# Modulation of the K-projection inputs moved ahead of its tiles through a schedule table, and the adaLN multiply-accumulate stream re-paced

A Trainium2 kernel in raw Bass, reviewed for correctness before it was run.

## The reference

~~~python
import jax
import jax.numpy as jnp
from jax import lax
import numpy as np
D_MODEL = 2048
BATCH = 1
SEQ = 256
DEPTH = 1
GRID_W = 64
CTX_LEN = 256
HEAD_DIM = 128
N_Q_HEADS = 16
N_KV_HEADS = 4
Q_PER_KV = N_Q_HEADS // N_KV_HEADS
ATTN_WIDTH = N_Q_HEADS * HEAD_DIM
KV_WIDTH = N_KV_HEADS * HEAD_DIM
N_FOURIER_GROUPS = 4
FOURIER_GROUP_DIM = 256
FOURIER_WIDTH = N_FOURIER_GROUPS * FOURIER_GROUP_DIM
N_BRANCHES = 2
Q_END = ATTN_WIDTH
K_END = Q_END + KV_WIDTH
V_END = K_END + KV_WIDTH
F_END = V_END + FOURIER_WIDTH
IN_WIDTH = F_END + N_BRANCHES * D_MODEL
D_FF = 4 * D_MODEL
N_MOD = 6
Q_BLOCK = 128
ROPE_THETA = 10000.0
ROPE_AXIS_PAIRS = HEAD_DIM // 4
EPS = 1e-6
kernel_name = 'hybrid_gqa_fnet_adaln_prefix_block'
def rmsnorm(x, g):
    xf = x.astype(jnp.float32)
    xf = xf * lax.rsqrt(jnp.mean(xf * xf, axis=-1, keepdims=True) + EPS)
    return (xf * g.astype(jnp.float32)).astype(x.dtype)
def modulate(h, shift, scale):
    return h * (1 + scale) + shift
def axial_rope_tables(rows):
    inv = 1.0 / (ROPE_THETA ** (jnp.arange(ROPE_AXIS_PAIRS, dtype=jnp.float32) / ROPE_AXIS_PAIRS))
    row_ang = jnp.arange(rows, dtype=jnp.float32)[:, None] * inv
    col_ang = jnp.arange(GRID_W, dtype=jnp.float32)[:, None] * inv
    ang = jnp.concatenate([
        jnp.broadcast_to(row_ang[:, None, :], (rows, GRID_W, ROPE_AXIS_PAIRS)),
        jnp.broadcast_to(col_ang[None, :, :], (rows, GRID_W, ROPE_AXIS_PAIRS))], axis=-1)
    ang = ang.reshape(rows * GRID_W, 2 * ROPE_AXIS_PAIRS)
    return jnp.cos(ang), jnp.sin(ang)
def apply_rope(x, cos, sin):
    xf = x.astype(jnp.float32).reshape(x.shape[:-1] + (HEAD_DIM // 2, 2))
    x1, x2 = xf[..., 0], xf[..., 1]
    c = cos[None, :, None, :]
    s = sin[None, :, None, :]
    out = jnp.stack([x1 * c - x2 * s, x1 * s + x2 * c], axis=-1)
    return out.reshape(x.shape).astype(x.dtype)
def heads(t, n_heads):
    return t.reshape(t.shape[0], t.shape[1], n_heads, HEAD_DIM)
def block_attention(q, k, v):
    b, n = q.shape[0], q.shape[1]
    nblk = n // Q_BLOCK
    qb = q.reshape(b, nblk, Q_BLOCK, N_KV_HEADS, Q_PER_KV, HEAD_DIM).transpose(1, 0, 2, 3, 4, 5)
    scale = HEAD_DIM ** -0.5
    def one_block(q_blk):
        s = jnp.einsum('bqhgd,bkhd->bhgqk', q_blk, k).astype(jnp.float32) * scale
        p = jax.nn.softmax(s, axis=-1).astype(v.dtype)
        return jnp.einsum('bhgqk,bkhd->bqhgd', p, v)
    o = lax.map(one_block, qb)
    return o.transpose(1, 0, 2, 3, 4, 5).reshape(b, n, ATTN_WIDTH)
def fourier_mix(u):
    b, n = u.shape[0], u.shape[1]
    ug = u.astype(jnp.float32).reshape(b, n, N_FOURIER_GROUPS, FOURIER_GROUP_DIM)
    f = jnp.fft.fft2(ug, axes=(1, 3), norm='ortho').real
    return f.reshape(b, n, FOURIER_WIDTH).astype(u.dtype)
def merge_branches(attn_o, four_in, gate_logits, w_attn_o, w_fourier, w_out):
    a = attn_o @ w_attn_o
    f = fourier_mix(four_in) @ w_fourier
    g_a, g_f = jnp.split(gate_logits, N_BRANCHES, axis=-1)
    return (jax.nn.sigmoid(g_a) * a + jax.nn.sigmoid(g_f) * f) @ w_out
def sq_relu_mlp(h, w1, w2):
    return jnp.square(jax.nn.relu(h @ w1)) @ w2
def setup_inputs(seed: int = 0) -> dict:
    key = jax.random.key(seed)
    ks = jax.random.split(key, 17)
    def nrm(k, shape, scale):
        return jax.random.normal(k, shape, dtype=jnp.float32) * scale
    return {
        'x': nrm(ks[0], (BATCH, SEQ, D_MODEL), 1.0),
        'c': nrm(ks[1], (BATCH, D_MODEL), 1.0),
        'ctx': nrm(ks[2], (BATCH, CTX_LEN, D_MODEL), 1.0),
        'c_ctx': nrm(ks[3], (D_MODEL,), 1.0),
        'w_ada': nrm(ks[4], (DEPTH, D_MODEL, N_MOD * D_MODEL), 0.5 * D_MODEL ** -0.5),
        'b_ada': nrm(ks[5], (DEPTH, N_MOD * D_MODEL), 0.02),
        'norm1_g': 1.0 + nrm(ks[6], (DEPTH, D_MODEL), 0.02),
        'w_in': nrm(ks[7], (DEPTH, D_MODEL, IN_WIDTH), D_MODEL ** -0.5),
        'q_norm_g': 1.0 + nrm(ks[8], (DEPTH, HEAD_DIM), 0.02),
        'k_norm_g': 1.0 + nrm(ks[9], (DEPTH, HEAD_DIM), 0.02),
        'w_attn_o': nrm(ks[10], (DEPTH, ATTN_WIDTH, D_MODEL), ATTN_WIDTH ** -0.5),
        'w_fourier': nrm(ks[11], (DEPTH, FOURIER_WIDTH, D_MODEL), FOURIER_WIDTH ** -0.5),
        'w_out': nrm(ks[12], (DEPTH, D_MODEL, D_MODEL), D_MODEL ** -0.5),
        'norm2_g': 1.0 + nrm(ks[13], (DEPTH, D_MODEL), 0.02),
        'w1': nrm(ks[14], (DEPTH, D_MODEL, D_FF), D_MODEL ** -0.5),
        'w2': nrm(ks[15], (DEPTH, D_FF, D_MODEL), D_FF ** -0.5),
        'final_norm_g': 1.0 + nrm(ks[16], (D_MODEL,), 0.02),
    }
def reference(x, c, ctx, c_ctx, w_ada, b_ada, norm1_g, w_in, q_norm_g, k_norm_g,
              w_attn_o, w_fourier, w_out, norm2_g, w1, w2, final_norm_g):
    n_lat = x.shape[1]
    ROWS = n_lat // GRID_W
    cos, sin = axial_rope_tables(ROWS)
    xc = ctx
    for l in range(DEPTH):
        need_ctx_out = l < DEPTH - 1
        w_in_l = w_in[l]
        mod = jax.nn.silu(c) @ w_ada[l] + b_ada[l]
        mod_c = jax.nn.silu(c_ctx) @ w_ada[l] + b_ada[l]
        sh1, sc1, g1, sh2, sc2, g2 = jnp.split(mod[:, None, :], N_MOD, axis=-1)
        csh1, csc1, cg1, csh2, csc2, cg2 = jnp.split(mod_c, N_MOD, axis=-1)
        h = modulate(rmsnorm(x, norm1_g[l]), sh1, sc1)
        hc = modulate(rmsnorm(xc, norm1_g[l]), csh1, csc1)
        p = h @ w_in_l
        q = apply_rope(rmsnorm(heads(p[..., :Q_END], N_Q_HEADS), q_norm_g[l]), cos, sin)
        k = apply_rope(rmsnorm(heads(p[..., Q_END:K_END], N_KV_HEADS), k_norm_g[l]), cos, sin)
        v = heads(p[..., K_END:V_END], N_KV_HEADS)
        kc = rmsnorm(heads(hc @ w_in_l[:, Q_END:K_END], N_KV_HEADS), k_norm_g[l])
        vc = heads(hc @ w_in_l[:, K_END:V_END], N_KV_HEADS)
        k_all = jnp.concatenate([k, kc], axis=1)
        v_all = jnp.concatenate([v, vc], axis=1)
        o = block_attention(q, k_all, v_all)
        y = merge_branches(o, p[..., V_END:F_END], p[..., F_END:], w_attn_o[l], w_fourier[l], w_out[l])
        if need_ctx_out:
            qc = rmsnorm(heads(hc @ w_in_l[:, :Q_END], N_Q_HEADS), q_norm_g[l])
            pcr = hc @ w_in_l[:, V_END:]
            oc = block_attention(qc, kc, vc)
            yc = merge_branches(oc, pcr[..., :FOURIER_WIDTH], pcr[..., FOURIER_WIDTH:],
                                w_attn_o[l], w_fourier[l], w_out[l])
            xc = xc + cg1 * yc
            hc2 = modulate(rmsnorm(xc, norm2_g[l]), csh2, csc2)
            xc = xc + cg2 * sq_relu_mlp(hc2, w1[l], w2[l])
        x = x + g1 * y
        h2 = modulate(rmsnorm(x, norm2_g[l]), sh2, sc2)
        x = x + g2 * sq_relu_mlp(h2, w1[l], w2[l])
    return rmsnorm(x, final_norm_g)
_drawn_inputs = setup_inputs
def setup_inputs(seed=0):
    import zlib
    import numpy as np
    out = dict(_drawn_inputs(seed))
    spreads = {}
    factors = {'ctx': 6.324,
     'norm1_g': 8.0,
     'q_norm_g': 8.0,
     'k_norm_g': 8.0,
     'norm2_g': 5.904,
     'final_norm_g': 2.914}
    for name, (base, spread) in spreads.items():
        noise = np.random.default_rng([zlib.crc32(name.encode()), seed]).standard_normal(out[name].shape)
        drawn = base * np.exp(spread * noise) if base else spread * noise
        out[name] = jnp.asarray(drawn.astype(out[name].dtype))
    for name, factor in factors.items():
        out[name] = (out[name] * factor).astype(out[name].dtype)
    return out
~~~

## The kernel before

This version passed the check below.

Parts that the change does not touch are left out, as marked.

~~~python
from contextlib import ExitStack
import numpy as np
import concourse.bass as bass
from concourse import mybir
F32 = mybir.dt.float32
F32R = mybir.dt.float32r
ALU = mybir.AluOpType
ACT = mybir.ActivationFunctionType
AX = mybir.AxisListType
P = 128
D = 2048
T = 256
TB = T // P
KT = D // P
HD = 128
NH = 16
NKV = 4
QPK = NH // NKV
DFF = 4 * D
FW = 1024
FG = 256
NC = 1024
HC = 512
EPS = 1e-6
SCALE = HD ** -0.5
K0, V0, FO0, GA0, GF0 = 2048, 2560, 3072, 4096, 6144
RAW = 8
SPL = 4
AHEAD = 2
CHUNKS = [("K", 8), ("V", 8), ("F", 16), ("Q0", 16), ("Q1", 16), ("GA0", 16), ("GA1", 16),
          ("GF0", 16), ("GF1", 16), ("A0", 16), ("B0", 8), ("A1", 16), ("B1", 8), ("O0", 16), ("O1", 16)]
CI = {name: i for i, (name, _) in enumerate(CHUNKS)}
MODS = ["S0", "C0", "S1", "C1"]
MOD_BANKS = {"S0": (0, 1), "C0": (2, 3), "S1": (4, 7), "C1": (4, 7)}
K_AMONG = {("S1", 9): 1, ("S1", 15): 1}
TILES, _k = [], 0
for _name in MODS:
    for _n in range(KT):
        TILES.append((_name, _n))
        for _ in range(K_AMONG.get((_name, _n), 0)):
            TILES.append(("K", _k))
            _k += 1
MODS_END = len(TILES)
for _name, _n in CHUNKS:
    TILES += [(_name, k) for k in range(_k if _name == "K" else 0, _n)]
LAST = {name: m for m, (name, _) in enumerate(TILES)}
FIRST = {name: TILES.index((name, 0)) for name in LAST}
M1 = len(TILES)
N1 = DFF // NC
M2 = M1 + N1 * KT
N2 = DFF // P * (D // NC)
CI1 = len(CHUNKS)
ADA_COLS = [6, 7, 8, 9, 4, 5, 10, 11]
STREAM = []
ADA_AT = {}
ADA_END = {}
_units, _n = 0.0, 0
for _m, (_name, _k) in enumerate(TILES):
    STREAM.append(("M", _m, 0))
    _units += 0.0 if _m < MODS_END else 2.0 if _name in "KV" else 1.0
    ADA_AT[_m] = []
    while _n < 128 and _n < _units * 0.6:
        ADA_AT[_m].append(_n)
        STREAM.append(("A", _n // KT, _n % KT))
        if _n % KT == KT - 1:
            ADA_END[_m] = _n // KT
        _n += 1
assert _n == 128
S1 = len(STREAM)
STREAM_AT = {("M", m): i for i, (kind, m, _) in enumerate(STREAM) if kind == "M"}
SQX = {8 + 2 * n: n for n in range(4)}
XN = {16 + n: n for n in range(4)}
TAB_K = 21
MOD_COLS = {LAST[name] + (2 if p < 3 else 1): p for p, name in enumerate(MODS)}
XTR = {22 + 2 * n: (("x", "c")[n % 2], n // 2) for n in range(16)}
FOUR1 = {FIRST["Q0"] + 1 + d: d for d in range(8)}
FOUR2 = {FIRST["Q0"] + 9 + g: g for g in range(4)}
KTR = {FIRST["V"] + 6 + t: t for t in range(4)}
ROPE_Q = {FIRST[f"Q{c}"] + 17 + g: (c, g) for c in range(2) for g in range(4)}
QTR = {FIRST[f"Q{c}"] + 19 + g: (c, g) for c in range(2) for g in range(4)}
UNITS = NH * TB
SLOT0 = FIRST["Q1"] + 8
SLOTS = {SLOT0 + 2 * u: u for u in range(UNITS + 3)}
OH = {SLOT0 + 2 * UNITS + 1 + g: g for g in range(4)}
OL = {SLOT0 + 2 * (UNITS + 2) + g: g for g in range(4)}
MTR = {FIRST["B0"] + 10 + g: (0, g) for g in range(4)} | {FIRST["O0"] + 1 + g: (1, g) for g in range(4)}
XS_NOW = 3
G1_LOAD, G2_LOAD, X_LOAD = FIRST["Q0"] + 24, FIRST["A0"] + 4, FIRST["A1"] + 20
ADA_SUM = {m + 1: jc for m, jc in ADA_END.items()}
ADA_SUM = {min(m, M1 - 1): jc for m, jc in ADA_SUM.items()}
MISC = [("vec", 0)]
for _m in range(M1):
    if _m in MOD_COLS:
        MISC.append(("mod", MOD_COLS[_m]))
    if _m in XTR:
        MISC.append(XTR[_m])
    if _m in ADA_SUM:
        MISC += [("ada", ADA_SUM[_m], h) for h in range(1 if ADA_SUM[_m] < 4 else 2)]
    if _m in KTR:
        MISC.append(("k", KTR[_m]))
    if _m in FOUR1:
        MISC.append(("four1", FOUR1[_m]))
    if _m in FOUR2:
        MISC.append(("four2", FOUR2[_m]))
    if _m in QTR:
        MISC.append(("q", QTR[_m]))
    if _m in MTR:
        MISC.append(("m", MTR[_m]))
MISC += [("xs", g) for g in range(8)]
MISC_AT, _uses = {}, {4: 0, 5: 0, 6: 0, 7: 0}
_busy_from = next(i for i, k in enumerate(MISC) if k == ("q", (0, 3))) + 1
_busy_to = next(i for i, k in enumerate(MISC) if k == ("m", (0, 0)))
_turn = 0
for _i, _key in enumerate(MISC):
    if _key[0] in ("vec", "mod", "x", "c"):
        _b = (5, 6)[_i % 2]
    elif _busy_from <= _i < _busy_to:
        _b = 5
    else:
        _b = (5, 6, 7)[_turn % 3]
        _turn += 1
    MISC_AT[_key] = (_b, _uses[_b])
    _uses[_b] += 1
HI = [("f", g) for g in range(4)] + [("o", g) for g in range(4)]
HI += [("m", k) for k in MTR.values()] + [("xs", k) for k in range(KT)]
HI_AT = {key: i + 1 for i, key in enumerate(HI)}
def block_program(nc, x, c, ctx_, c_ctx, w_ada, b_ada, norm1_g, w_in, q_norm_g, k_norm_g,
                  w_attn_o, w_fourier, w_out, norm2_g, w1, w2, final_norm_g,
                  identity, dft, rope_c, rope_s, out):
    with ExitStack() as stack:
        base = (nc.sbuf_base + 63) // 64 * 64
        where = {}
        at = base
        for region, size in [("raw", RAW * NC * 4 // 1024), ("wh", 16), ("wl", 16), ("acc", 8), ("h", 32), ("x", 16), ("c", 32),
                             ("q", 16), ("kv", 16), ("f", 16), ("p", 8), ("g1", 8)]:
            where[region] = at
# ... lines 137 to 231 left out
        bank = [stack.enter_context(nc.psum_tensor(f"bank{i}", [P, HC], F32)) for i in range(8)]
        def sem(name):
            return stack.enter_context(nc.semaphore(name))
# ... lines 235 to 303 left out
        def wait_bank(eng, ci, last, b):
            if b < 3:
                eng.wait_ge(bank_full, 3 * ci + b + 1)
            else:
                eng.wait_ge(gemm_done, last + 1)
        @block.sync
        def _(sp):
            def slot_free(s):
# ... lines 312 to 314 left out
                if kind == "M":
                    sp.wait_ge(wl_done, a + 1)
                else:
                    sp.wait_ge(mac_step, a * KT + k + 1)
            def tile_source(m):
                name, k = TILES[m]
                r = slice(k * P, (k + 1) * P)
                if name in MODS:
                    chunk = "SC".index(name[0]) * 2 + int(name[1])
                    return w_ada[r, chunk * NC:(chunk + 1) * NC]
                if name in "KV":
                    col = K0 if name == "K" else V0
                    return w_in[2 * k * P:2 * (k + 1) * P, col:col + HC].rearrange("(t p) n -> p t n", p=P)
                col0 = {"F": FO0, "Q0": 0, "Q1": NC, "GA0": GA0, "GA1": GA0 + NC, "GF0": GF0, "GF1": GF0 + NC}
# ... lines 329 to 332 left out
            for s, (kind, a, k) in enumerate(STREAM):
                if kind == "M" and a == G1_LOAD:
                    b, n = MISC_AT["four2", 3]
                    sp.wait_ge(misc_full[b], n + 1)
                    sp.dma_start(g1row[:], b_ada[2 * D:3 * D].partition_broadcast(P)).then_inc(g1_in, 16)
                if kind == "M" and a == G2_LOAD:
                    sp.wait_ge(pv_done, UNITS)
                    sp.dma_start(g2row[:], b_ada[5 * D:6 * D].partition_broadcast(P)).then_inc(g2_in, 16)
                if kind == "M" and a == X_LOAD:
                    sp.wait_ge(gemm_done, LAST["A1"] + 1)
                    sp.dma_start(x1[:], x.rearrange("(b p) n -> p b n", p=P)).then_inc(xr_in, 16)
                slot_free(s)
                if kind == "M":
                    src = tile_source(a)
                else:
                    src = w_ada[k * P:(k + 1) * P, ADA_COLS[a] * NC:(ADA_COLS[a] + 1) * NC]
                dst = raw[:, s % RAW, :]
                if kind == "M" and TILES[a][0] in "KV":
                    dst = dst.rearrange("p (t n) -> p t n", t=2)
                sp.dma_start(dst, src).then_inc(raw_full[s % RAW], 16)
            def load_w1(i, k):
                s = S1 + k
                if isinstance(i, int) and i == 0 and k < RAW:
                    slot_free(s)
                else:
                    sp.wait_ge(wl_done, i * KT + (M1 + k - RAW + 1))
                sp.dma_start(raw[:, s % RAW, :], w1[k * P:(k + 1) * P, bass.ts(i, NC)])\
# ... lines 360 to 409 left out
        def _(act):
# ... lines 411 to 434 left out
            def split_hi(m_wait, slot_wait, s, m, n_raw):
# ... lines 436 to 438 left out
                nc.scalar.activation(wh[:, m % SPL, :], raw[:, s % RAW, :], ACT.Copy).then_inc(wh_done, 1)
            def modulate_hi(k):
                act.wait_ge(gain_ready, 1 if k < 4 else 2)
                for src, dst, vv in ((xhT, hT, 0), (chT, cT, 1)):
                    misc_wait_freed(act, (("x", "c")[vv], k))
# ... lines 444 to 458 left out
            def post(m):
                name, k = TILES[m]
                if m in SQX:
                    n = SQX[m]
# ... lines 463 to 466 left out
                    nc.scalar.activation(junk_x[:], t[:, n % 2, :], ACT.Square, accum_out=ssx[:, n:n + 1])\
                        .then_inc(sqx_ready, 1)
                if name in MODS and k == KT - 1:
                    p = MODS.index(name)
                    act.wait_ge(gemm_done, m + 1)
                    if p:
# ... lines 473 to 533 left out
                if m in SLOTS:
                    u = SLOTS[m]
                    if u < UNITS:
                        h, t = divmod(u, TB)
                        col = 8 * t + h % 8
                        act.wait_ge(nb_ready, u + 1)
                        if u >= 2:
                            act.wait_ge(pt_full, u - 1)
                        nc.scalar.activation(probs[:, u % 2, :], bank[4][:], ACT.Exp, bias=nb[:, u:u + 1],
                                             scale=qs[:, h // 8, col:col + 1], accum_out=rsum[:, u:u + 1])\
                            .then_inc(exp_done, 1)
                    if 2 <= u < UNITS + 2:
                        w = u - 2
                        act.wait_ge(pt_full, w + 1)
                        if w >= 2:
                            act.wait_ge(pv_done, w - 1)
                        nc.scalar.activation(probsT[:, w % 2, :, :].rearrange("p k q -> p (k q)"), bank[6][:], ACT.Copy)\
                            .then_inc(pt_ready, 1)
                    if 3 <= u:
                        w = u - 3
                        h, t = divmod(w, TB)
                        act.wait_ge(pv_done, w + 1)
                        nc.scalar.activation(oT[:, h, t * P:(t + 1) * P], bank[7][:, 0:P], ACT.Copy)\
                            .then_inc(o_ready, 1)
                for ch in range(2):
                    if m == LAST[f"GA{ch}"]:
                        if ch == 0:
                            misc_wait_full(act, ("q", (1, 3)))
                        evacuate(f"GA{ch}", ACT.Tanh, cut(gateA, ch * NC), scale=0.5)
                    if m == LAST[f"GF{ch}"]:
                        evacuate(f"GF{ch}", ACT.Tanh, cut(gateF, ch * NC), scale=0.5)
                if m in OH:
                    g = OH[m]
                    act.wait_ge(s_done, UNITS)
                    act.wait_ge(o_ready, 8 * (g + 1))
                    nc.scalar.activation(oS[0][:, 4 * g:4 * g + 4, :], oT[:, 4 * g:4 * g + 4, :], ACT.Copy)\
                        .then_inc(hi_done, 1)
                if m in MTR:
                    ch, g = MTR[m]
                    b = misc_wait_full(act, ("m", (ch, g)))
                    f = 8 * ch + 2 * g
                    nc.scalar.activation(mT[0][:, f:f + 2, :].rearrange("p f t -> p (f t)"), b[:], ACT.Copy, scale=0.5)\
                        .then_inc(hi_done, 1)
                for ch in range(2):
                    if m == LAST[f"O{ch}"]:
                        for b in range(4):
                            n = 4 * ch + b
                            act.wait_ge(x1_ready, n + 1)
                            if n:
                                act.wait_ge(sq1_ready, n)
                            nc.scalar.activation(junk_1[:, b, :], cut(x1, ch * NC)(b), ACT.Square,
                                                 accum_out=ss1[:, b % 2, 2 * ch + b // 2:2 * ch + b // 2 + 1])\
                                .then_inc(sq1_ready, 1)
            def modulate2_hi(g):
                b = misc_wait_full(act, ("xs", g))
                for j in range(2):
                    f = 2 * g + j
                    nc.scalar.activation(h2T[0][:, f, :], b[:, j * T:(j + 1) * T], ACT.Identity,
                                         bias=mods2[:, 0, f:f + 1], scale=gain2[:, f:f + 1]).then_inc(hi_done, 1)
            for m, (name, k) in enumerate(TILES):
                if name == "K":
                    modulate_hi(k)
                s = STREAM_AT["M", m]
                split_hi(m, m - SPL + 1 if m >= SPL else None, s, m, 16 * (s // RAW + 1))
                if m >= AHEAD:
                    post(m - AHEAD)
            def hi_1(i, k):
                s = S1 + k
                split_hi(None, i * KT + (M1 + k - SPL + 1), s, k, i * (16 * KT // RAW) + 16 * (s // RAW + 1))
            def hidden(i, g):
                act.wait_ge(hT_full, i * 4 + (g + 1))
                nc.scalar.activation(hid[:, bass.ds(i * 8 + 2 * g, 2), :], bank[4 + g][:].rearrange("p (f t) -> p f t", f=2),
                                     ACT.Square).then_inc(hid_ready, 1)
            for k in range(KT):
                hi_1(0, k)
                if k < AHEAD:
                    post(M1 - AHEAD + k)
                if k == AHEAD - 1:
                    for g in range(XS_NOW):
                        modulate2_hi(g)
                if AHEAD <= k and XS_NOW + k - AHEAD < 8:
                    modulate2_hi(XS_NOW + k - AHEAD)
            with nc.scalar.Fori(1, N1) as i:
                for k in range(KT):
                    hi_1(i, k)
                    if 3 <= k < 7:
                        hidden(i - 1, k - 3)
            def hi_2(g, j):
                s = S1 + j
                if j % 4 == 0:
                    q = j // 4
                    if not (isinstance(g, int) and g == 0):
                        act.wait_ge(gemm_done, g * 8 + (M2 + j - 4))
                    nc.scalar.activation(hidS[0][:, q, :, :], hid[:, bass.ds(g * 4 + 2 * q, 2), :], ACT.Copy)\
                        .then_inc(hs_hi, 1)
                split_hi(None, g * 8 + (M2 + j - SPL + 1), s, j,
                         g * (16 * 8 // RAW) + 16 * ((s + (M2 - M1)) // RAW + 1))
            for j in range(8):
                hi_2(0, j)
                if j == 1:
                    for g in range(4):
                        hidden(N1 - 1, g)
            with nc.scalar.Fori(1, N2 // 8) as g:
                for j in range(8):
                    hi_2(g, j)
            for b in range(8):
                n, half, t = b // 4, b // 2 % 2, b % 2
                act.wait_ge(x2_ready, b + 1)
                if b:
                    act.wait_ge(sq2_ready, b)
                nc.scalar.activation(junk_2[:, b, :], x1[:, t, n * NC + half * HC:n * NC + (half + 1) * HC], ACT.Square,
                                     accum_out=ss2[:, t, 2 * n + half:2 * n + half + 1]).then_inc(sq2_ready, 1)
        @block.vector
        def _(dve):
            steps = [0]
            def then(ins):
                steps[0] += 1
                ins.then_inc(dve_step, 1)
                dve.wait_ge(dve_step, steps[0])
            dve.wait_ge(tanh_ready, 1)
            then(nc.vector.tensor_scalar(th[:], th[:], 1.0, 0.5, ALU.add, ALU.mult))
            nc.vector.tensor_tensor(cc[:].rearrange("p k v -> p v k"), th[:],
# ... lines 656 to 668 left out
            def mod_columns(p):
# ... lines 670 to 679 left out
                if kind == 1:
# ... lines 681 to 686 left out
                    ins.then_inc(gain_ready, 1)
            def modulate_lo(k):
                for vv, (src, dst) in enumerate(((xhT, hT), (chT, cT))):
                    n = 2 * k + vv
                    misc_wait_freed(dve, (("x", "c")[vv], k))
                    dve.wait_ge(gain_ready, 1 if k < 4 else 2)
                    if n >= 2:
                        dve.wait_ge(h_lo, n - 1)
# ... lines 695 to 706 left out
            def mac(j):
                jc, k = divmod(j, KT)
                s = STREAM.index(("A", jc, k))
                dve.wait_ge(raw_full[s % RAW], 16 * (s // RAW + 1))
                if k == 0:
                    if jc == 0:
                        dve.wait_ge(gemm_done, MODS_END)
                        misc_wait_full(dve, ("mod", 3))
                    if jc >= 2:
                        misc_wait_full(dve, ("ada", jc - 2, 0 if jc < 6 else 1))
                    nc.vector.tensor_scalar(acc[:, jc % 2, :], raw[:, s % RAW, :], cc[:, k, 0:1], None, ALU.mult)\
                        .then_inc(mac_step, 1)
                else:
                    dve.wait_ge(mac_step, j)
                    nc.vector.scalar_tensor_tensor(acc[:, jc % 2, :], raw[:, s % RAW, :], cc[:, k, 0:1], acc[:, jc % 2, :],
# ... lines 722 to 735 left out
            def post(m):
# ... lines 737 to 742 left out
                if m == TAB_K:
                    dve.wait_ge(rope_in, 64)
                    rope_tables(1)
                if m in MOD_COLS and MOD_COLS[m] < 3:
                    mod_columns(MOD_COLS[m])
                if m in ADA_SUM:
                    jc = ADA_SUM[m]
                    if jc < 4:
# ... lines 751 to 756 left out
                        if kind == 1:
                            misc_wait_freed(dve, ("ada", jc, 0))
                            nc.vector.scalar_tensor_tensor(gain2[:, f], mods2[:, 1, f], 1.0,
                                                           cols[:, 48 + 8 * half:56 + 8 * half], ALU.add, ALU.mult)\
                                .then_inc(g_done, 1)
                    else:
                        row, arrived = ((g1row, g1_in), (g2row, g2_in))[(jc - 4) // 2]
                        dve.wait_ge(arrived, 16)
# ... lines 765 to 770 left out
                if 0 <= t < 4:
# ... lines 772 to 775 left out
                    if t < TB:
                        then(rotate(src, dst, t, NKV))
                    else:
                        then(nc.vector.tensor_tensor(d3, s3, gq[:, 1, :].unsqueeze(1).to_broadcast([P, NKV, HD]), ALU.mult))
                    if t == 3:
# ... lines 781 to 816 left out
                            .then_inc(pn_ready, 1)
                if m in OL:
                    g = OL[m]
                    dve.wait_ge(pv_done, UNITS)
                    dve.wait_ge(hi_done, HI_AT["o", g])
                    nc.vector.tensor_tensor(oS[1][:, 4 * g:4 * g + 4, :], oT[:, 4 * g:4 * g + 4, :],
                                            oS[0][:, 4 * g:4 * g + 4, :].bitcast(F32), ALU.subtract).then_inc(ol_done, 1)
                for ch in range(2):
                    if m == LAST[f"A{ch}"]:
                        dve.wait_ge(bank_free, 4 * CI["GF1"] + 4)
                        for b in range(4):
                            wait_bank(dve, CI[f"A{ch}"], m, b)
                            part = cut(gateA, ch * NC)(b)
                            nc.vector.scalar_tensor_tensor(part, part, 1.0, bank[b][:], ALU.add, ALU.mult)\
                                .then_inc(bank_free, 1)
                    if m == LAST[f"B{ch}"]:
                        for b in range(4):
                            wait_bank(dve, CI[f"B{ch}"], m, b)
                            part = cut(gateF, ch * NC)(b)
                            nc.vector.scalar_tensor_tensor(part, part, 1.0, bank[b][:], ALU.add, ALU.mult)\
                                .then_inc(bank_free, 1)
                        for b in range(4):
                            dve.wait_ge(bank_free, 4 * CI[f"B{ch}"] + b + 1)
                            part = cut(gateA, ch * NC)(b)
                            nc.vector.tensor_tensor(part, part, cut(gateF, ch * NC)(b), ALU.add).then_inc(mid_done, 1)
                    if m == LAST[f"O{ch}"]:
                        dve.wait_ge(xr_in, 16)
                        for b in range(4):
                            n = 4 * ch + b
                            wait_bank(dve, CI[f"O{ch}"], m, b)
                            col = ch * NC + b // 2 * HC
                            if ch:
                                dve.wait_ge(x1_ready, b + 1)
                            nc.vector.tensor_tensor(scr[:, b, :], bank[b][:], g1row[:, col:col + HC], ALU.mult)\
                                .then_inc(bank_free, 1)
                            dve.wait_ge(bank_free, 4 * CI[f"O{ch}"] + b + 1)
                            part = cut(x1, ch * NC)(b)
                            nc.vector.tensor_tensor(part, part, scr[:, b, :], ALU.add).then_inc(x1_ready, 1)
                if m in MTR:
                    ch, g = MTR[m]
                    b = misc_wait_full(dve, ("m", (ch, g)))
                    dve.wait_ge(hi_done, HI_AT["m", (ch, g)])
                    f = 8 * ch + 2 * g
                    nc.vector.scalar_tensor_tensor(mT[1][:, f:f + 2, :].rearrange("p f t -> p (f t)"), b[:], 0.5,
                                                   mT[0][:, f:f + 2, :].rearrange("p f t -> p (f t)").bitcast(F32),
                                                   ALU.mult, ALU.subtract)\
                        .then_inc(misc_free[MISC_AT["m", (ch, g)][0]], 1)
            def modulate2_lo(g):
                b = misc_wait_full(dve, ("xs", g))
                dve.wait_ge(hi_done, HI_AT["xs", 2 * g + 1])
                if g >= 2:
                    misc_wait_freed(dve, ("xs", g - 2))
                for j in range(2):
                    f = 2 * g + j
                    then(nc.vector.tensor_scalar(hmod2[:, g % 2, j, :], b[:, j * T:(j + 1) * T], gain2[:, f:f + 1],
                                                 mods2[:, 0, f:f + 1], ALU.mult, ALU.add))
                nc.vector.tensor_tensor(h2T[1][:, 2 * g:2 * g + 2, :], hmod2[:, g % 2, :, :],
                                        h2T[0][:, 2 * g:2 * g + 2, :].bitcast(F32), ALU.subtract)\
                    .then_inc(misc_free[MISC_AT["xs", g][0]], 1)
            for m, (name, k) in enumerate(TILES):
                if name == "K":
                    if k == 4:
                        mod_columns(3)
                    modulate_lo(k)
                split_lo(m + 1, STREAM_AT["M", m], m)
                for j in ADA_AT[m]:
                    mac(j)
                if m >= AHEAD:
                    post(m - AHEAD)
            def lo_1(i, k):
                split_lo(i * KT + (M1 + k + 1), S1 + k, k)
            def relu(i):
                for b in range(4):
                    if b < 3:
                        dve.wait_ge(bank_full, i * 3 + (3 * CI1 + b + 1))
                    else:
                        dve.wait_ge(gemm_done, i * KT + (M1 + KT))
                    if b == 0:
                        if not (isinstance(i, int) and i == 0):
                            dve.wait_ge(hT_full, i * 4)
                    nc.vector.tensor_scalar(hs[:, b % 2, b // 2 * HC:(b // 2 + 1) * HC], bank[b][:], 0.0, None, ALU.max)\
                        .then_inc(bank_free, 1)
            for k in range(KT):
                lo_1(0, k)
                if k < AHEAD:
                    post(M1 - AHEAD + k)
                if k == AHEAD - 1:
                    dve.wait_ge(rstd_ready, 5)
                    for half in range(2):
                        for t in range(TB):
                            nc.vector.tensor_scalar(xs[:, t, half * NC:(half + 1) * NC], x1[:, t, half * NC:(half + 1) * NC],
                                                    rs1[:, t:t + 1], None, ALU.mult).then_inc(xs_ready, 1)
                    dve.wait_ge(g_done, 2)
                    for g in range(XS_NOW):
                        modulate2_lo(g)
                if AHEAD <= k and XS_NOW + k - AHEAD < 8:
                    modulate2_lo(XS_NOW + k - AHEAD)
            with nc.vector.Fori(1, N1) as i:
                for k in range(KT):
                    lo_1(i, k)
                    if k == 1:
                        relu(i - 1)
            def lo_2(g, j):
                if j % 4 == 0:
                    q = j // 4
                    dve.wait_ge(hs_hi, g * 2 + (q + 1))
                    nc.vector.tensor_tensor(hidS[1][:, q, :, :], hid[:, bass.ds(g * 4 + 2 * q, 2), :],
                                            hidS[0][:, q, :, :].bitcast(F32), ALU.subtract).then_inc(hs_lo, 1)
                split_lo(g * 8 + (M2 + j + 1), S1 + j, j)
            for j in range(8):
                lo_2(0, j)
                if j == 1:
                    relu(N1 - 1)
            with nc.vector.Fori(1, N2 // 8) as g:
                for j in range(8):
                    lo_2(g, j)
            for b in range(8):
                n, half, t = b // 4, b // 2 % 2, b % 2
                if b % 4 < 3:
                    dve.wait_ge(bank_full, 3 * (CI1 + N1) + 3 * n + b % 4 + 1)
                else:
                    dve.wait_ge(gemm_done, M2 + N2 - 1 + n)
                col = n * NC + half * HC
                then(nc.vector.tensor_tensor(scr2[:, b, :], bank[b][:], g2row[:, col:col + HC], ALU.mult))
# ... lines 941 to 948 left out
        def _(pe):
# ... lines 950 to 954 left out
            def products(b, terms, start, stop):
                for j, (a_hi, a_lo, w_hi, w_lo) in enumerate(terms):
                    first, last = start and j == 0, stop and j == len(terms) - 1
                    nc.tensor.matmul(bank[b][:], a_hi, w_hi, start=first, stop=False)
                    nc.tensor.matmul(bank[b][:], a_hi, w_lo, start=False, stop=False)
# ... lines 960 to 985 left out
            def hook(m):
# ... lines 987 to 998 left out
                if m in ADA_SUM:
                    jc = ADA_SUM[m]
                    pe.wait_ge(mac_step, KT * (jc + 1))
                    if jc < 4:
# ... lines 1003 to 1006 left out
                        ins.then_inc(full, 1)
                    else:
                        for half in range(2):
                            b, full = misc_take(("ada", jc, half))
# ... lines 1011 to 1028 left out
                if m in FOUR2:
# ... lines 1030 to 1034 left out
                    for o in range(2):
                        for e in range(2):
                            for part, tab in ((0, 0), (1, 2 * FG)):
                                ins = nc.tensor.matmul(b[:, o * T:(o + 1) * T], dft_sb[:, e, tab + o * P:tab + (o + 1) * P],
                                                       ab[:, 2 * g + e, part * T:(part + 1) * T],
                                                       start=(e == 0 and part == 0), stop=(e == 1 and part == 1))
                    ins.then_inc(full, 1)
                if m in QTR:
# ... lines 1043 to 1050 left out
                if m in SLOTS:
                    u = SLOTS[m]
                    if u == 0:
# ... lines 1054 to 1056 left out
                        for bb in (6, 7):
                            pe.wait_ge(misc_free[bb], max(n + 1 for key, (x_, n) in MISC_AT.items()
                                                          if x_ == bb and MISC.index(key) < _busy_from))
                    if u < UNITS:
                        h, t = divmod(u, TB)
                        if h % 8 == 0 and t == 0:
                            for g in range(4):
                                misc_wait_freed(pe, ("q", (h // 8, g)))
# ... lines 1065 to 1087 left out
                if m in MTR:
                    ch, g = MTR[m]
                    if ch == 0 and g == 0:
                        pe.wait_ge(o_ready, UNITS)
                    pe.wait_ge(mid_done, 4 * (ch + 1))
                    token_transposes(("m", (ch, g)), gateA, 8 * ch + 2 * g)
            for m, (name, k) in enumerate(TILES):
                last = m == LAST[name]
                if name == "K":
                    pe.wait_ge(h_lo, 2 * (k + 1))
                pe.wait_ge(wl_done, m + 1)
                if name in MODS:
                    if name == "C1" and k == 0:
                        pe.wait_ge(modrow_ready, 6)
                    for half in range(2):
                        for part in (wh, wl):
                            ins = nc.tensor.matmul(bank[MOD_BANKS[name][half]][:], cc4[:, 4 * k:4 * k + P],
                                                   part[:, m % SPL, half * HC:(half + 1) * HC],
                                                   start=(k == 0 and part is wh), stop=(k == KT - 1 and part is wl))
                    ins.then_inc(gemm_done, 1)
                elif name in "KV":
                    for t in range(4):
                        if k == 0:
                            if name == "K":
                                pe.wait_ge(modrow_ready, 4)
                            else:
                                pe.wait_ge(bank_free, 4 * CI["K"] + t + 1)
                        a = hT if t < TB else cT
                        cols_t = slice(t % 2 * P, (t % 2 + 1) * P)
                        ins = products(t, [(a[0][:, 2 * k + j, cols_t], a[1][:, 2 * k + j, cols_t],
# ... lines 1118 to 1121 left out
                        elif last:
                            ins.then_inc(bank_full, 1)
                else:
                    a = {"A": oS, "B": yT, "O": mT}.get(name[0], hT)
                    if name[0] == "A" and k % 4 == 0:
                        pe.wait_ge(ol_done, k // 4 + 1)
                    if name == "B0" and k == 0:
                        for g in range(4):
                            misc_wait_freed(pe, ("four2", g))
                    if name[0] == "O" and k % 2 == 0 and name == "O0":
                        misc_wait_freed(pe, ("m", divmod(k // 2, 4)))
                    tile_products(a, k, m % SPL, range(4), k == 0, last, 4 * CI[name] - 3 if k == 0 else None)
                hook(m)
            def xs_transposes(g):
                pe.wait_ge(xs_ready, 2 if g < 4 else 4)
                token_transposes(("xs", g), xs, 2 * g)
            for g in range(XS_NOW):
                xs_transposes(g)
            def first_product(i, k):
                pe.wait_ge(wl_done, i * KT + (M1 + k + 1))
                if isinstance(i, int) and i == 0 and k % 2 == 0:
                    misc_wait_freed(pe, ("xs", k // 2))
                tile_products(h2T, k, k % SPL, range(4), k == 0, k == KT - 1,
                              i * 4 + (4 * CI1 - 3) if k == 0 else None)
            def hidden_transposes(i, g):
                if g == 0:
                    pe.wait_ge(bank_free, i * 4 + 4 * (CI1 + 1))
                if isinstance(i, int) and i == 0:
                    if g in (1, 2, 3):
                        pe.wait_ge(misc_free[4 + g], _uses[4 + g])
                else:
                    pe.wait_ge(hid_ready, i * 4 + (g - 3))
                for n in range(4):
# ... lines 1155 to 1172 left out
            def second_product(g, j, start, stop):
# ... lines 1174 to 1176 left out
                n = j % 2
                if start and j == 0:
                    pe.wait_ge(bank_free, 4 * (CI1 + N1))
                if start and j == 1:
                    pe.wait_ge(hid_ready, 4 * N1)
                q, e = divmod(j // 2, 2)
                tile_products([hidS[0][:, q, :, :], hidS[1][:, q, :, :]], e, j % SPL, range(4 * n, 4 * n + 4),
                              start and j < 2, stop and j >= 6)
            for j in range(8):
                second_product(0, j, True, False)
# ... lines 1187 to 1208 left out
INPUTS = ["x", "c", "ctx", "c_ctx", "w_ada", "b_ada", "norm1_g", "w_in", "q_norm_g", "k_norm_g", "w_attn_o",
          "w_fourier", "w_out", "norm2_g", "w1", "w2", "final_norm_g"]
def kernel(**inputs):
# ... lines 1212 to 1215 left out
    for name in INPUTS:
        a = np.ascontiguousarray(inputs[name])
        if a.shape[0] == 1 and a.ndim > 1:
            a = a[0]
        arrays[f"in_{name}"] = a
    arrays |= {f"in_{name}": a for name, a in constants().items()}
    for name, a in arrays.items():
        args.append(nc.dram_tensor(name, a.shape, mybir.dt.from_np(a.dtype), kind="ExternalInput").ap())
    out = nc.dram_tensor("out_0", (T, D), F32, kind="ExternalOutput").ap()
# ... lines 1225 to 1228 left out
~~~

## The change

Except for k = 4, whose offset is 0, the modulated activations hT and cT are now produced a tile or two before the K tile that reads them, so TensorE no longer waits for ScalarE and VectorE at each K tile. A table `MODULATE` maps a tile index to the K step to modulate, and both engines look it up in place of testing `name == "K"`. The adaLN multiply-accumulates start two tiles later, which leaves VectorE free for this work, and run at a slightly higher rate (0.62 instead of 0.6); all 128 still fit.

~~~diff
--- before.py
+++ after.py
@@ -56,11 +56,11 @@
 ADA_END = {}
 _units, _n = 0.0, 0
 for _m, (_name, _k) in enumerate(TILES):
     STREAM.append(("M", _m, 0))
-    _units += 0.0 if _m < MODS_END else 2.0 if _name in "KV" else 1.0
+    _units += 0.0 if _m < MODS_END + 2 else 2.0 if _name in "KV" else 1.0
     ADA_AT[_m] = []
-    while _n < 128 and _n < _units * 0.6:
+    while _n < 128 and _n < _units * 0.62:
         ADA_AT[_m].append(_n)
         STREAM.append(("A", _n // KT, _n % KT))
         if _n % KT == KT - 1:
             ADA_END[_m] = _n // KT
@@ -72,8 +72,9 @@
 XN = {16 + n: n for n in range(4)}
 TAB_K = 21
 MOD_COLS = {LAST[name] + (2 if p < 3 else 1): p for p, name in enumerate(MODS)}
 XTR = {22 + 2 * n: (("x", "c")[n % 2], n // 2) for n in range(16)}
+MODULATE = {TILES.index(("K", k)) - (2 if k < 4 else 0 if k == 4 else 1): k for k in range(8)}
 FOUR1 = {FIRST["Q0"] + 1 + d: d for d in range(8)}
 FOUR2 = {FIRST["Q0"] + 9 + g: g for g in range(4)}
 KTR = {FIRST["V"] + 6 + t: t for t in range(4)}
 ROPE_Q = {FIRST[f"Q{c}"] + 17 + g: (c, g) for c in range(2) for g in range(4)}
@@ -590,10 +591,10 @@
                     f = 2 * g + j
                     nc.scalar.activation(h2T[0][:, f, :], b[:, j * T:(j + 1) * T], ACT.Identity,
                                          bias=mods2[:, 0, f:f + 1], scale=gain2[:, f:f + 1]).then_inc(hi_done, 1)
             for m, (name, k) in enumerate(TILES):
-                if name == "K":
-                    modulate_hi(k)
+                if m in MODULATE:
+                    modulate_hi(MODULATE[m])
                 s = STREAM_AT["M", m]
                 split_hi(m, m - SPL + 1 if m >= SPL else None, s, m, 16 * (s // RAW + 1))
                 if m >= AHEAD:
                     post(m - AHEAD)
@@ -873,12 +874,12 @@
                 nc.vector.tensor_tensor(h2T[1][:, 2 * g:2 * g + 2, :], hmod2[:, g % 2, :, :],
                                         h2T[0][:, 2 * g:2 * g + 2, :].bitcast(F32), ALU.subtract)\
                     .then_inc(misc_free[MISC_AT["xs", g][0]], 1)
             for m, (name, k) in enumerate(TILES):
-                if name == "K":
-                    if k == 4:
+                if m in MODULATE:
+                    if MODULATE[m] == 4:
                         mod_columns(3)
-                    modulate_lo(k)
+                    modulate_lo(MODULATE[m])
                 split_lo(m + 1, STREAM_AT["M", m], m)
                 for j in ADA_AT[m]:
                     mac(j)
                 if m >= AHEAD:
~~~

## The check

The check is the build for the chip, then a run in the instruction-level simulator with its race detector on. The run must end, and the outputs must be finite and agree with the reference within bounds. The ways it can end:

A. it passes
B. a data race: two accesses to the same memory (SBUF, PSUM or DRAM) that nothing orders, a PSUM bank conflict among them
C. a semaphore race: a wait that different increments can meet, or an increment or clear that is not ordered with a wait and can change what the wait sees
D. deadlock or hang: instructions wait on each other for ever, whether the build finds the cycle, the simulator stops, or the run times out
E. NaN or inf turns up in an output or on the way
F. wrong values: finite, but they differ from the reference by more than the check allows
G. a read of memory that was never written or still holds another tile's data, or an access out of bounds
H. the build refuses the kernel: no space, an operand or instruction that the hardware rules do not allow, or a check of the builder such as low-precision accumulation
I. the chip stops the program with an error

## The review, before the run

**Tile indices.** S0 is m 0–15 and C0 is 16–31. S1 is 32–48 with K0 at 42, and K1 follows at 49. C1 is 50–65, so `MODS_END` is 66. The remaining K steps are consecutive: K2 to K7 at 66 to 71. V is 72–79 and `M1` is 272.

**The new table (least trust).** `MODULATE` subtracts `2 if k < 4 else 0 if k == 4 else 1`:
- k = 0, 1, 2, 3 give keys 40, 47, 64, 65.
- k = 4 gives 68 − 0 = 68.
- k = 5 gives 69 − 1 = 68.
- k = 6 and 7 give 69 and 70.

Two entries share key 68. A dict comprehension keeps the later one, so the table is `{40:0, 47:1, 64:2, 65:3, 68:5, 69:6, 70:7}`. Step 4 is gone without an error.

**What depended on step 4.**
- VectorE calls `mod_columns(3)` only under `if MODULATE[m] == 4`. That is never true, and `post` excludes it with `MOD_COLS[m] < 3`.
- `mod_columns` raises `gain_ready` under `if kind == 1`, which fits the scale rows p = 1 and p = 3. With p = 3 skipped, `gain_ready` stops at 1.
- At m = 68 ScalarE enters `modulate_hi(5)`. Its first statement is `act.wait_ge(gain_ready, 1 if k < 4 else 2)`, which needs 2 and is never met.
- VectorE enters `modulate_lo(5)` at the same m and has the same wait.
- Even without that wait, n = 10 there and `dve.wait_ge(h_lo, n - 1)` needs 9. Steps 0 to 3 give `h_lo` = 8.
- TensorE at K4 (m = 68) needs `pe.wait_ge(h_lo, 2 * (k + 1))` = 10, against 8. K7 would need 16, and seven steps can give at most 14.
- The sync queue fills its raw slots and then waits in `slot_free` on `wl_done`, which VectorE no longer raises.

No engine can release another. TensorE also cannot reach a read of the unwritten `hT[:, 8:10]`, because its wait on `h_lo` comes first.

**Does anything fail earlier than m = 68?**
- Step 0 at m = 40 needs x0 and c0. Their transposes are at hooks 22 and 24, with posts two tiles later. Step 3 at 65 needs 34 and 36. Safe.
- `gain_ready` ≥ 1 comes from `mod_columns(1)`, keyed 33 and run at m = 35, before 40. Safe.
- Steps 0 to 3 use shift and scale columns 0–7, which come from S0 and C0 only. Safe.
- Early writes of hT and cT go to blocks no earlier K step reads, and steps 0 to 3 still run in order on both engines. The visible waits are unchanged. Some aliasing declarations are left out, but steps 0 and 1 already ran among the transposes before the change.
- ScalarE and VectorE use the same table before their splits of the same tile, so their relative order is kept. No new cycle appears for k < 4.

**Re-paced accumulation.** Units now start at m = 68. The total is 4·2 + 8·2 + 192 = 216, and 216 · 0.62 = 133.9, so `assert _n == 128` holds. The last MAC falls at m = 260 and its sum at 261, inside `M1`. The jc = 4 and jc = 6 sums come after `G1_LOAD` (120) and `G2_LOAD` (196). `MISC` and `MISC_AT` are recomputed from the same tables, so bank turns follow. The first MAC is at m = 68, after the VectorE wait that is never met, so none of this is reached.

**Shapes, dtypes, numerics.** No operand, tile shape or instruction changes, so nothing new gives the builder cause to refuse an operand. Values never reach the output.

**Chances.** A 1%, B 1%, C 1%, D 94%, E 0%, F 1%, G 1%, H 1%, I 0%.

Forecast: D

## The result

The version deadlocked.

~~~text
DeadlockException: Deadlock detected!
simulate(): machine quiescent with 5 timeline(s) still parked — deadlock:
  core 0 I-1207: parked on SemWait { wait: SyncWait { sync_type: semaphore, id: 147, ant_name: Some("sqk_ready"), wait_mode: sem_ge_imm, wait_value: Some(16), wait_reg: None }, receive_overhead_ns: 8 }
  core 0 I-1558: parked on SemWait { wait: SyncWait { sync_type: semaphore, id: 130, ant_name: Some("gain_ready"), wait_mode: sem_ge_imm, wait_value: Some(2), wait_reg: None }, receive_overhead_ns: 4 }
  core 0 I-286: parked on SemWait { wait: SyncWait { sync_type: semaphore, id: 135, ant_name: Some("wl_done"), wait_mode: sem_ge_imm, wait_value: Some(69), wait_reg: None }, receive_overhead_ns: 0 }
  core 0 I-3312: parked on SemWait { wait: SyncWait { sync_type: semaphore, id: 130, ant_name: Some("gain_ready"), wait_mode: sem_ge_imm, wait_value: Some(2), wait_reg: None }, receive_overhead_ns: 11 }
  core 0 I-5617: parked on SemWait { wait: SyncWait { sync_type: semaphore, id: 133, ant_name: Some("h_lo"), wait_mode: sem_ge_imm, wait_value: Some(10), wait_reg: None }, receive_overhead_ns: 12 }
  The program has branches, so an instruction said to be still to come may never run.
  Core 0: DVE is stuck at I-3312 (EventSemaphore, just before kernel.py:698): gain_ready (Sem130) is 1 and must be >= 2. Everything found on this core that adds to it has run; DVE I-3179 (TensorScalarPtr, kernel.py:685) is the last in program order.
  Core 0: ACT is stuck at I-1558 (EventSemaphore, just before kernel.py:446): gain_ready (Sem130) is 1 and must be >= 2. Everything found on this core that adds to it has run; DVE I-3179 (TensorScalarPtr, kernel.py:685) is the last in program order.
  Core 0: PE is stuck at I-5617 (EventSemaphore, just before kernel.py:959): h_lo (Sem133) is 8 and must be >= 10. DVE I-3317 (TensorTensor, kernel.py:702) would add 1, but comes 4 instructions after I-3312, where DVE is stuck; 5 more instructions would add to it.
  Core 0: PL is stuck at I-1207 (EventSemaphore, just before kernel.py:391): sqk_ready (Sem147) is 0 and must be >= 16. ACT I-1610 (Activation, kernel.py:459) would add 1, but comes 35 instructions after I-1558, where ACT is stuck; 15 more instructions would add to it.
  Core 0: SP is stuck at I-286 (DMACopy, kernel.py:353): wl_done (Sem135) is 68 and must be >= 69. DVE I-3327 (TensorTensor, kernel.py:706) would add 1, but comes 10 instructions after I-3312, where DVE is stuck; 251 more instructions would add to it.
~~~

## The repair

A later version passed the same check. Against the failing version:

~~~diff
--- before.py
+++ after.py
@@ -67,19 +67,21 @@
         _n += 1
 assert _n == 128
 S1 = len(STREAM)
 STREAM_AT = {("M", m): i for i, (kind, m, _) in enumerate(STREAM) if kind == "M"}
 SQX = {8 + 2 * n: n for n in range(4)}
 XN = {16 + n: n for n in range(4)}
 TAB_K = 21
 MOD_COLS = {LAST[name] + (2 if p < 3 else 1): p for p, name in enumerate(MODS)}
 XTR = {22 + 2 * n: (("x", "c")[n % 2], n // 2) for n in range(16)}
-MODULATE = {TILES.index(("K", k)) - (2 if k < 4 else 0 if k == 4 else 1): k for k in range(8)}
+MODULATE = {}
+for _k in range(8):
+    MODULATE.setdefault(TILES.index(("K", _k)) - (2 if _k < 4 else 0 if _k == 4 else 1), []).append(_k)
 FOUR1 = {FIRST["Q0"] + 1 + d: d for d in range(8)}
 FOUR2 = {FIRST["Q0"] + 9 + g: g for g in range(4)}
 KTR = {FIRST["V"] + 6 + t: t for t in range(4)}
 ROPE_Q = {FIRST[f"Q{c}"] + 17 + g: (c, g) for c in range(2) for g in range(4)}
 QTR = {FIRST[f"Q{c}"] + 19 + g: (c, g) for c in range(2) for g in range(4)}
 UNITS = NH * TB
 SLOT0 = FIRST["Q1"] + 8
 SLOTS = {SLOT0 + 2 * u: u for u in range(UNITS + 3)}
 OH = {SLOT0 + 2 * UNITS + 1 + g: g for g in range(4)}
@@ -586,20 +588,20 @@
                                                  accum_out=ss1[:, b % 2, 2 * ch + b // 2:2 * ch + b // 2 + 1])\
                                 .then_inc(sq1_ready, 1)
             def modulate2_hi(g):
                 b = misc_wait_full(act, ("xs", g))
                 for j in range(2):
                     f = 2 * g + j
                     nc.scalar.activation(h2T[0][:, f, :], b[:, j * T:(j + 1) * T], ACT.Identity,
                                          bias=mods2[:, 0, f:f + 1], scale=gain2[:, f:f + 1]).then_inc(hi_done, 1)
             for m, (name, k) in enumerate(TILES):
-                if m in MODULATE:
-                    modulate_hi(MODULATE[m])
+                for f2 in MODULATE.get(m, []):
+                    modulate_hi(f2)
                 s = STREAM_AT["M", m]
                 split_hi(m, m - SPL + 1 if m >= SPL else None, s, m, 16 * (s // RAW + 1))
                 if m >= AHEAD:
                     post(m - AHEAD)
             def hi_1(i, k):
                 s = S1 + k
                 split_hi(None, i * KT + (M1 + k - SPL + 1), s, k, i * (16 * KT // RAW) + 16 * (s // RAW + 1))
             def hidden(i, g):
                 act.wait_ge(hT_full, i * 4 + (g + 1))
@@ -869,22 +871,22 @@
                     misc_wait_freed(dve, ("xs", g - 2))
                 for j in range(2):
                     f = 2 * g + j
                     then(nc.vector.tensor_scalar(hmod2[:, g % 2, j, :], b[:, j * T:(j + 1) * T], gain2[:, f:f + 1],
                                                  mods2[:, 0, f:f + 1], ALU.mult, ALU.add))
                 nc.vector.tensor_tensor(h2T[1][:, 2 * g:2 * g + 2, :], hmod2[:, g % 2, :, :],
                                         h2T[0][:, 2 * g:2 * g + 2, :].bitcast(F32), ALU.subtract)\
                     .then_inc(misc_free[MISC_AT["xs", g][0]], 1)
             for m, (name, k) in enumerate(TILES):
-                if m in MODULATE:
-                    if MODULATE[m] == 4:
+                for f2 in MODULATE.get(m, []):
+                    if f2 == 4:
                         mod_columns(3)
-                    modulate_lo(MODULATE[m])
+                    modulate_lo(f2)
                 split_lo(m + 1, STREAM_AT["M", m], m)
                 for j in ADA_AT[m]:
                     mac(j)
                 if m >= AHEAD:
                     post(m - AHEAD)
             def lo_1(i, k):
                 split_lo(i * KT + (M1 + k + 1), S1 + k, k)
             def relu(i):
                 for b in range(4):
~~~

## Why

**The fault.** The table line is

`MODULATE = {TILES.index(("K", k)) - (2 if k < 4 else 0 if k == 4 else 1): k for k in range(8)}`

K2 to K7 sit at tiles 66 to 71. K4 is tile 68 and gets offset 0, so its key is 68. K5 is tile 69 and gets offset 1, so its key is also 68. A dict comprehension keeps the last value for a repeated key, so 68 maps to 5. The table has seven entries and step 4 is in none of them. Nothing is raised when the table is built.

Two things vanish with step 4. The first is the pair `modulate_hi(4)` and `modulate_lo(4)`. The second is `mod_columns(3)`, whose only remaining call stands under `if MODULATE[m] == 4:`, because `post` takes it only when `MOD_COLS[m] < 3`.

**How the message comes about.**
- `mod_columns` raises `gain_ready` under `if kind == 1`. Without p = 3 the count ends at 1. The tool says so: "gain_ready (Sem130) is 1 and must be >= 2. Everything found on this core that adds to it has run".
- At m = 68 DVE enters `modulate_lo(5)`, which stands before `split_lo(m + 1, ...)` in the same trip. It parks on `dve.wait_ge(gain_ready, 1 if k < 4 else 2)`. `wl_done` is therefore left at 68, one for each of tiles 0 to 67.
- ACT enters `modulate_hi(5)` at m = 68, before its `split_hi`, and parks on the same count.
- PE at K4 parks on `pe.wait_ge(h_lo, 2 * (k + 1))`, which is 10. Steps 0 to 3 gave 8. The next adder comes after DVE's stuck instruction in DVE's own order.
- SP parks on `wl_done` >= 69, and the next adder again stands behind DVE's stuck instruction.
- PL parks on `sqk_ready` >= 16. Its next adder stands behind ACT's stuck instruction.

So this is no circle of waits. DVE and ACT wait for an increment that the program does not contain, and PE, SP and PL wait behind those two.

The tool's count for `h_lo` confirms the missing step. One instruction plus "5 more instructions" is six, two each for steps 5, 6 and 7. With the 8 already made that gives 14, where K7 needs 16. Relaxing the `gain_ready` wait alone would not have helped, since `modulate_lo(5)` next asks for `h_lo` >= 9 on DVE itself.

**The repair.** `MODULATE.setdefault(..., []).append(_k)` makes each value a list, so key 68 holds `[4, 5]`, in that order. Both engine loops become `for f2 in MODULATE.get(m, []):`. DVE at m = 68 then runs `mod_columns(3)`, step 4 and step 5. `gain_ready` can reach 2 and `h_lo` can reach 16. This is a cure: the lost work is back in the program, no wait was weakened, and the version passed the check.

The table lines and both loops all belong to the cure, because a list value needs a loop. The name `f2` carries no meaning. The re-pacing (`MODS_END + 2` and `0.62`) and the earlier placement of steps 0 to 3 are untouched by the repair, so they were not the cause.

**Not settled.** The failing run stopped at tile 68, so it says nothing of the later code. The runs do not show whether the new schedule is faster.

## On a chip

The fault would do harm on a chip too: DVE and ACT would wait for a second `gain_ready` increment that no instruction makes, and the execute would hang until its timeout. This rests on the code and on the Trainium skill's page "Debugging Trainium Hangs", which names unsatisfiable semaphore waits as a cause of hangs; it was not run on a chip.

## The review in hindsight

The review was right in cause and in letter. The deciding step was to write the keys out as numbers instead of reading the offsets as a shape: "k = 4 gives 68 − 0 = 68" beside "k = 5 gives 69 − 1 = 68", followed by the remark that "a dict comprehension keeps the later one".

It then followed what hung on step 4. It found that `mod_columns(3)` had lost its only call, that `gain_ready` stops at 1, and that `h_lo` stands at 8 against TensorE's 10. All three numbers appear in the tool's message. It also predicted the sync queue's park on `wl_done`, and it placed TensorE's `h_lo` wait ahead of any read of the unwritten blocks, which closed letter G.

The Pool engine's park on `sqk_ready` is not mentioned, but that code is among the lines left out. No real flaw shows in the argument.

## What to carry to other kernels

When a schedule is turned into a table keyed by a computed index, write out every key and check that there are as many entries as steps. In Python a repeated dict key drops the earlier step without an error. Keys collide where the offset grows by as much as the base index does, as here from 68 − 0 to 69 − 1. For any step that could be lost, look for other calls that hang on its number, and compare each semaphore's total increments with its largest wait.
